# A change to a kernel

A Trainium2 kernel in raw Bass. Each change is traced through the code before it is run; then its result is given, and at the end why.

## The inputs

From the reference program:

~~~python
D_MODEL = 2048
BATCH = 1
SEQ = 1024
DEPTH = 1
DEC_BATCH = 1
DEC_SEQ = 64
PAST_LEN = 256
CHUNK = 64
E_POOL = 1024
N_POOL_GROUPS = 4
POOL_GROUP = E_POOL // N_POOL_GROUPS
POOL_WINDOWS = (2, 4, 8, 16)
POOL_BUF = max(POOL_WINDOWS) - 1
E_CONV = 1024
CONV_WIDTH = 3
CONV_BUF = CONV_WIDTH - 1
SPLIT_SIZES = (E_POOL, E_POOL, E_CONV, E_CONV, E_CONV, E_CONV, D_MODEL, D_MODEL)
IN_COLS = sum(SPLIT_SIZES)
SPLIT_IDX = tuple(int(i) for i in np.cumsum(SPLIT_SIZES)[:-1])
EPS = 1e-6
kernel_name = 'hybrid_pool_shortconv_gated_stream_step'
_drawn_inputs = setup_inputs
def setup_inputs(seed: int = 0) -> dict:
    key = jax.random.key(seed)
    ks = jax.random.split(key, 14)
    f32 = jnp.float32
    return {
        'x_prompt': jax.random.normal(ks[0], (BATCH, SEQ, D_MODEL), f32),
        'x_sample': jax.random.normal(ks[1], (DEC_BATCH, DEC_SEQ, D_MODEL), f32),
        'state_pool': jax.random.normal(ks[2], (DEPTH, DEC_BATCH, POOL_BUF, E_POOL), f32),
        'state_conv': jax.random.normal(ks[3], (DEPTH, DEC_BATCH, CONV_BUF, E_CONV), f32),
        'norm_g': 1.0 + 0.02 * jax.random.normal(ks[4], (DEPTH, D_MODEL), f32),
        'w_in': jax.random.normal(ks[5], (DEPTH, D_MODEL, IN_COLS), f32) * D_MODEL ** -0.5,
        'b_gate': 0.02 * jax.random.normal(ks[6], (DEPTH, 2 * D_MODEL), f32),
        'w_pool_mix': jax.random.normal(ks[7], (DEPTH, N_POOL_GROUPS, POOL_GROUP, POOL_GROUP), f32) * POOL_GROUP ** -0.5,
        'pool_scale': 1.0 + 0.02 * jax.random.normal(ks[8], (DEPTH, E_POOL), f32),
        'w_conv': jax.random.normal(ks[9], (DEPTH, CONV_WIDTH, E_CONV), f32) * CONV_WIDTH ** -0.5,
        'w_proj_pool': jax.random.normal(ks[10], (DEPTH, E_POOL, D_MODEL), f32) * E_POOL ** -0.5,
        'w_proj_conv': jax.random.normal(ks[11], (DEPTH, E_CONV, D_MODEL), f32) * E_CONV ** -0.5,
        'w_out': jax.random.normal(ks[12], (DEPTH, D_MODEL, D_MODEL), f32) * D_MODEL ** -0.5,
        'final_norm_g': 1.0 + 0.02 * jax.random.normal(ks[13], (D_MODEL,), f32),
    }
def setup_inputs(seed=0):
    import zlib
    import numpy as np
    out = dict(_drawn_inputs(seed))
    spreads = {}
    factors = {}
    for name, (base, spread) in spreads.items():
        noise = np.random.default_rng([zlib.crc32(name.encode()), seed]).standard_normal(out[name].shape)
        drawn = base * np.exp(spread * noise) if base else spread * noise
        out[name] = __import__('jax').numpy.asarray(drawn.astype(out[name].dtype))
    for name, factor in factors.items():
        out[name] = (out[name] * factor).astype(out[name].dtype)
    return out
~~~

## The kernel

This version passes the check below. Parts that the changes do not touch are left out, as marked.

~~~python
from contextlib import ExitStack
import concourse.bass as bass
from concourse import mybir
F32 = mybir.dt.float32
F32R = mybir.dt.float32r
ALU = mybir.AluOpType
ACT = mybir.ActivationFunctionType
P = 128
EPS = 1e-6
WINDOWS = (2, 4, 8, 16)
def bass_hybrid_stream_step(nc, x_prompt, x_sample, state_pool, state_conv, norm_g, w_in, b_gate,
                            w_pool_mix, pool_scale, w_conv, w_proj_pool, w_proj_conv, w_out,
# ... lines 13 to 16 left out
    E = w_proj_pool.shape[1]
# ... lines 18 to 20 left out
    GROUP = w_pool_mix.shape[2]
    HALO = POOL_BUF + CONV_BUF
    TOK = SEQ + DEC
    TH = TOK // 2
    HC = TH // 2
    TT = -(-TOK // P)
    KD = D // P
    KE = E // P
    KQ = 4
    NG = E // GROUP
    R = 4
# ... lines 32 to 36 left out
    NQ = 7
    TARGET = ((0, 0), (1, 1), (0, 1), (0, 1), (1, 1), (0, 0), (1, 0))
    XA, ZA, V, BG, CG, ZB, GA = (k * NG for k in range(7))
    GB = GA + 2 * NG
    ORDER, KIND = [], []
# ... lines 42 to 51 left out
    H0, H1, YA, YB, M0, M1 = range(6)
    SIZES = (NIN, NIN, NOUT, NOUT)
    FIRST = [sum(SIZES[:ph]) for ph in range(5)]
    NP = FIRST[4]
    CONV0 = 4 * NG
    GB0 = 8 * NG
# ... lines 58 to 61 left out
    NC = 2
    SLOT0 = NC * NQ - 4 * NC
    CLASSIC = ((0, 0), (1, 0), (2, 1), (3, 1), (0, 2), (1, 2), (2, 3), (3, 3))
    COUPLED = [FIRST[ph + 1] - 2 for ph in (H0, H1, YA, YB)]
    TURN = ((0, 0), (0, 1), (0, 2), (1, 0), (0, 3), (1, 1), (0, 4), (1, 2), (0, 5), (1, 3), (0, 6), (1, 4), (1, 5),
            (1, 6))
    TURN0 = ((0, 1), (0, 0), (1, 0), (0, 2), *TURN[4:])
# ... lines 69 to 71 left out
    QUAD0 = 6
    QUADS = range(QUAD0, COUPLED[H0], 2)
    L0, L1, L2, L3, L4, L5, L6 = range(NQ, 2 * NQ)
# ... lines 75 to 79 left out
    FIRST_LINK_TURN = ((0, 0), (0, L1), (0, 1), (0, L0), (0, 2), (0, 3), (0, L2), (0, 4), (0, L3), (1, 0), (0, L5),
                       (0, L4), (1, 2), (0, L6), (1, 4), (1, 1))
    LAST_LINK_TURN = ((0, 0), (0, L1), (0, 1), (0, L0), (0, 2), (0, Q0), (0, Q1), (0, L2), (0, Q2), (0, Q3), (0, 4),
# ... lines 83 to 101 stand in the diff
    NS = n_slots
    SLOT = {e: s for s, e in AT_SLOT.items()}
    def in_quad(g):
# ... lines 105 to 110 stand in the diff
        return LINKS[0] - 1 <= g <= LINKS[-1]
    def pair_of(s):
        return AT_SLOT[s] if s in AT_SLOT else divmod(s, NQ)
    def done_of(s):
        if s >= NC * NQ:
            return 8 * NC + s - NC * NQ + 1
        g, i = divmod(s - SLOT0, 4)
        return 8 * g + 4 + i + 1
    def split_of_slot(n):
        return n - SLOT0 + 1
    def sums_of(g, q):
        return SUM_COUNT[g, q]
# ... lines 123 to 127 left out
        elif a in LINKS:
# ... lines 129 to 132 left out
    def has_own_sum(n):
        return AT_SLOT[n][1] % NQ in (1, 2, 3, 4) and AT_SLOT[n] not in MOVED_SUMS
    SUM_COUNT, SUM_HOME = {}, {}
    ring_at = 0
# ... lines 137 to 144 stand in the diff
        if a in LINKS:
            SUM_HOME |= {(a, Q1): 0, (a, Q2): 0, (a, Q3): 2, (a, Q4): 2}
    RAW_BEFORE = {m: m - 3 for m in range(3, 2 * NP)}
# ... lines 148 to 152 left out
    RAW_BEFORE[2 * QUAD0 + 3] = 2 * QUAD0 - 1
    for a in QUADS:
        RAW_BEFORE[2 * a + 2] = 2 * a
# ... lines 156 to 161 stand in the diff
    RAW_X, RAW_Y = 3, 4
    RAW_TILE, RAW_COUNT = {}, {}
    for m in range(2 * NP):
# ... lines 165 to 167 left out
    def operands_of(ph, o):
        return NQ * (ph - 1) + o + 1
    ACT_Q = (0, 1, 2, 6)
    act_count, dve_count = {}, {}
# ... lines 172 to 190 left out
    def ring(g):
        ph = phase(g)
        if ph in (H0, H1):
            return (g - (ph == H1)) % 3
        return (g - FIRST[ph] + 1) % 2
# ... lines 196 to 209 left out
    with ExitStack() as ctx:
        def sem(name):
            return ctx.enter_context(nc.semaphore(name))
        def tile(name, shape, dt=F32):
            return ctx.enter_context(nc.sbuf_tensor(name, [P, *shape], dt))
        OPS_B = NQ * KQ * 2 * TH * 4
        PB_B = 2 * TOK * 4
        XE_N = POOL_BUF + SEQ + POOL_BUF + DEC
        U_N = CONV_BUF + SEQ + CONV_BUF + DEC
        XE_B = -(-2 * XE_N * 4 // 32) * 32
# ... lines 220 to 223 left out
        DS0 = WS0 + XE_B
# ... lines 225 to 233 left out
        def at(name, offset, shape, dt=F32):
            n = 4
            for k in shape:
                n *= k
            assert offset + n <= ARENA, name
            return nc.alloc_sbuf_tensor_at(name, [P, *shape], dt, offset=base + offset)
        ops = at("ops", 0, [NQ, KQ, 2, TH], F32R)
        ops_raw = [at(f"ops_raw{q}", q * KQ * 2 * TH * 4, [KQ, 2, TH]) for q in range(NQ)]
        pb = [at(f"pb{k}", PB0 + k * PB_B, [2, TOK]) for k in range(3)]
# ... lines 243 to 257 left out
        waiting = {ph: {o: at(f"waiting{ph}_{o}", WS0, [KQ, TH]) for o in (0, 6)} for ph in (H1, YA, YB)}
        T2_AT = ((DS0, DS0 + DS_B, WS0), (WS0 + DS_B, XE0, XE0 + DS_B))
        t2 = [[at(f"t2_{c}{i}", o, [2, 2, HC], F32R) for i, o in enumerate(T2_AT[c % 2])] for c in (0, 1, 2)]
# ... lines 261 to 266 stand in the diff
        xn = [at(f"xn{t}", place * OP_B + t0 * D * 4, [D])
              for t, (place, t0) in enumerate(((0, 0), (0, 1), (5, 0), (5, 1), (6, 0), (3, 0), (3, 1), (1, 0), (1, 1)))]
        h1raw = at("h1raw", 2 * OP_B, [3, KQ, TOK])
# ... lines 270 to 325 left out
        opq = {ph: nc.dram_tensor(f"opq{ph}", (P, 8, KQ, TH if ph < M0 else AH), F32, kind="Internal").ap()
               for ph in (H1, YA, YB, M0, M1)}
# ... lines 328 to 333 stand in the diff
        flat = [b[:, :, :].rearrange("p b n -> p (b n)") for b in ps]
        def in_couple(g):
            return g in COUPLED or g - 1 in COUPLED
        def bank(s):
            g, q = pair_of(s)
            if in_quad(g):
                x = (first_of(g) - QUAD0) // 2 % 2
                if q >= 2 * NQ:
# ... lines 342 to 347 stand in the diff
                other = third = 2 + g % 2
            if g - 1 in STARTS:
                chain = 3
            k = third if q in (1, 3) else other if q == 5 else chain
            if g < NC:
                k = (s - SLOT0) % 2
            return k
        def link_half(q):
            return 1 if q in (Q1, Q3, Q5) else 0
        def psum(s):
            q = pair_of(s)[1]
            if q >= 2 * NQ:
                return ps[2][:, link_half(q), 0:HC]
            return ps[bank(s)][:, :, 0:HC]
        def out_tile(g):
            return pb_first if g == 0 else pb_second if g == 1 else pb[ring(g)]
        def target(s):
            g, q = pair_of(s)
            c, th = TARGET[q]
            if g < NC:
                g, i = divmod(s - SLOT0, 4)
                th, c = divmod(i, 2)
            return out_tile(g)[:, c, th * TH:(th + 1) * TH].rearrange("p (b n) -> p b n", n=HC)
        def quad_target(s):
            a, q = AT_SLOT[s]
            b, half = TARGET[q - NQ]
            return out_tile(a + b)[:, :, half * HC:(half + 1) * HC]
# ... lines 375 to 379 left out
        def bank_halves(s):
            q = pair_of(s)[1]
            return [(2, link_half(q))] if q >= 2 * NQ else [(bank(s), 0), (bank(s), 1)]
        BANK_BEFORE, last_on = {}, {}
# ... lines 384 to 389 stand in the diff
        def b_block(c, j, k):
            return ops[:, SPLIT_OPS[c], 2 * j:2 * j + 2, :, k * HC:(k + 1) * HC]
        V_B, V_S, V_W = 0, 2 * KD, 2 * KD + KE
# ... lines 393 to 397 left out
        def per_channel(c):
            return vec[:, c:c + 1]
        def f32(a):
            return a.bitcast(F32)
# ... lines 402 to 421 left out
        h1_stored = sem("h1_stored")
        t_made = sem("t_made")
# ... lines 424 to 429 stand in the diff
        t2_kept = sem("t2_kept")
        b01_kept = sem("b01_kept")
        t4_landed = sem("t4_landed")
        b01_landed = sem("b01_landed")
        raw_landed = [sem(f"raw_landed{k}") for k in range(5)]
        s_made = sem("s_made")
        w_hi = sem("w_hi")
        w_lo = sem("w_lo")
        product_done = sem("product_done")
        act_drained = sem("act_drained")
        dve_drained = sem("dve_drained")
        ops_hi = sem("ops_hi")
        ops_lo = sem("ops_lo")
# ... lines 443 to 448 left out
        pb_landed = [sem(f"pb_landed{k}") for k in range(3)]
# ... lines 450 to 459 left out
        mix_done = sem("mix_done")
        za_sigmoid = sem("za_sigmoid")
        za_gated = sem("za_gated")
        ya_made = sem("ya_made")
# ... lines 464 to 471 left out
        gate_made = sem("gate_made")
# ... lines 473 to 576 left out
        block = ctx.enter_context(nc.Block())
# ... lines 578 to 589 left out
        for ph in (H1, YA, YB):
            b = COUPLED[ph - 1] + 1
            for o in range(NQ):
                s = BASE[b - 1] + {0: 1, 6: 7}[o] if o in waiting[ph] else SLOT[b, o] + 1
                LOADED.setdefault(s, []).append((ph, o))
        MERGED_AT = {}
        for g in range(FIRST[YA], NP - 1):
# ... lines 597 to 599 left out
                both = a + 9, a + 11
            elif in_couple(g):
# ... lines 602 to 609 stand in the diff
                STORED_AT[SLOT[a + 2, Q5] + 2] = a + 1
            else:
# ... lines 612 to 614 left out
        QUAD_LOADS = {BASE[QUAD0 - 1] + 4: (2 * QUAD0 + 3,)}
        for a in QUADS:
# ... lines 617 to 620 left out
            elif a + 2 in QUADS:
                at_slots = ((5, 2 * a + 2), (11, 2 * a + 4), (13, 2 * a + 7), (16, 2 * a + 5))
            else:
# ... lines 624 to 629 stand in the diff
        T2_AT_SLOT = {}
        for c in (0, 1):
            for k, o in enumerate(T2_OFF[c]):
# ... lines 633 to 635 left out
        PIECE_STEPS = (L1, L2, L4)
        PIECES = [(a, q) for a in QUADS[1:] for q in PIECE_STEPS]
# ... lines 638 to 663 left out
        USES = 8
# ... lines 665 to 726 left out
        FIRST_SUMS = ((T1, B12, B11), (T2, B22, T1), (T3, B22, B12), (T4, B21, T2))
# ... lines 728 to 739 left out
        landed_after, n_landed = {}, [0, 0, 0]
# ... lines 741 to 746 left out
        def wait_product_drained(eng, s):
            if s in act_count:
                eng.wait_ge(act_drained, act_count[s])
            if s in dve_count:
                eng.wait_ge(dve_drained, dve_count[s])
# ... lines 752 to 767 left out
        def _(sp):
            def load_weights(m):
                if m >= 2 * NP:
                    return
                if RAW_TILE[m] == RAW_X:
# ... lines 773 to 775 left out
                    if ph == H1:
                        sp.wait_ge(yb_made, 2 * NG)
                    if ph in (YA, YB):
                        wait_x_split(sp, ph - 1)
                elif RAW_TILE[m] == RAW_Y:
                    sp.wait_ge(product_done, done_of(SLOT[QUADS[-1], Q1]))
                elif m >= 3:
                    before = RAW_BEFORE[m]
                    g, h = divmod(before, 2)
                    if g < NC:
# ... lines 786 to 791 stand in the diff
                            sp.wait_ge(w_lo, split_of_slot(SLOT[g, L5]))
                        else:
                            sp.wait_ge(w_lo, split_of_slot(SLOT[g - 1, L6]))
                    elif in_quad(g):
                        if g in QUADS:
                            sp.wait_ge(w_lo, split_of_slot(SLOT[g, L5]))
                        else:
                            sp.wait_ge(w_lo, split_of_slot(SLOT[g - 1, L6]))
                            sp.wait_ge(s_made, sums_of(g, 3))
                    else:
                        sp.wait_ge(w_lo, split_of_slot(SLOT[g, 6]))
                sp.dma_start(raw_pair(m), weights_of(m // 2, m % 2)).then_inc(raw_landed[RAW_TILE[m]], 16)
            def load_pieces(a, q):
                n = PIECES.index((a, q))
                if n == 0:
                    sp.wait_ge(product_done, done_of(SLOT[QUAD0, L4]))
                    sp.wait_ge(pieces_stored, 96)
# ... lines 809 to 814 stand in the diff
                kind, i = (KIND[j - 3], (j - 3 - CONV0) // 4) if j >= 3 else (None, 0)
                if j < 3:
                    sp.wait_ge(pb_stored[ring(g)], stored_after[g - 4])
                elif kind == "xa":
                    sp.wait_ge(dve_drained, dve_count[SLOT[before, 6]])
# ... lines 820 to 926 left out
            for s in range(NC * NQ, NS):
# ... lines 928 to 934 left out
                if s == BASE[QUAD0]:
                    sp.wait_ge(product_done, done_of(SLOT[QUAD0 - 1, 6]))
                    sp.wait_ge(b01_kept, 48)
                    sp.wait_ge(t2_kept, 32)
                    for c in (0, 1):
# ... lines 940 to 945 stand in the diff
                    sp.dma_start(f32(b01(2)), kept_t[2]).then_inc(t4_third_landed, 16)
                if s == SLOT[QUADS[-1], Q6] + 1:
                    sp.wait_ge(product_done, done_of(SLOT[QUADS[-1], Q6]))
                    sp.dma_start(f32(b01(2)), kept_b[2]).then_inc(b01_third_landed, 16)
                if s == SLOT[QUADS[-1], L6] + 1:
# ... lines 951 to 957 stand in the diff
                if q == 0:
                    if ph == H1 and j < CONV0 and j % 4 == 1:
# ... lines 960 to 963 left out
                if r is not None and r >= 2:
                    i, c = NOUT - 1, {10: 0, 12: 1}.get(r, -1)
                if ph in (YA, YB) and 0 <= c < 2:
# ... lines 967 to 973 stand in the diff
                for e in LOADED.get(s, ()):
                    load_operand(*e)
# ... lines 976 to 978 left out
                if r == 4:
                    sp.wait_ge(product_done, done_of(SLOT[NP - 1, 0]))
                    load_t(0)
                if r == 6:
                    sp.wait_ge(product_done, done_of(SLOT[NP - 1, 1]))
# ... lines 984 to 1056 left out
        def _(pool):
# ... lines 1058 to 1169 left out
            for s in range(NC * NQ, NS):
# ... lines 1171 to 1181 left out
                    if ph == YA and j == 3:
                        store_states()
                if q == 4 and ph == H1 and CONV0 < j <= GB0 and (j - CONV0) % 4 == 0:
# ... lines 1185 to 1190 stand in the diff
                        pool.dma_start(kept_b[c], f32(b01(c))).then_inc(b01_kept, 16)
                for c in (0, 1):
                    for i in range(3):
                        if (c, 9 + i) in T2_AT_SLOT.get(s, ()):
                            pool.wait_ge(t2_made[c], 10 + i)
                            pool.dma_start(kept_p[i, :, c], f32(t2[c][i][:, :, :, :])).then_inc(pieces_stored, 16)
                for c in (0, 1, 2):
                    if (c, 7) in T2_AT_SLOT.get(s, ()):
                        pool.wait_ge(t2_made[c], 8)
                        pool.dma_start(kept_t[c], f32(t2[c][2][:, :, :, :])).then_inc(t2_kept, 16)
# ... lines 1201 to 1219 left out
        def _(pe):
            def terms(b, w_slot, operand, weights, halves, fresh):
                for w, half in ((hi, 0), (hi, 1), (lo, 0)):
                    if w is lo:
                        pe.wait_ge(w_lo, weights)
                    elif half == 0:
                        pe.wait_ge(w_hi, weights)
                    if w is hi and halves is not None:
                        pe.wait_ge((halves[0], halves[1])[half], halves[2])
                    for kt in range(KQ):
                        for c in (0, 1):
                            mm = nc.tensor.matmul(ps[b][:, c, 0:HC], w[:, w_slot, kt * P:(kt + 1) * P],
                                                  operand[:, kt, half, c * HC:(c + 1) * HC],
                                                  start=fresh and kt == 0 and w is hi and half == 0,
                                                  stop=kt == KQ - 1 and w is lo, skip_group_check=not fresh)
                mm.then_inc(product_done, 1)
# ... lines 1236 to 1265 left out
                      i in (0, 1, 4, 5))
            def quad_product(s):
                a, q = AT_SLOT[s]
# ... lines 1269 to 1275 stand in the diff
                        pe.wait_ge(t2_made[c], T2_STEPS - {L1: 2, L2: 1, L4: 0}[q])
                if (a, q) == (QUAD0, L6):
                    pe.wait_ge(t4_landed, 32)
                b = bank(s)
                for w, half in ((hi, 0), (hi, 1), (lo, 0)):
                    if w is lo:
                        pe.wait_ge(w_lo, split_of_slot(s))
                    elif half == 0:
                        pe.wait_ge(w_hi, split_of_slot(s))
# ... lines 1285 to 1291 stand in the diff
                                                  operand[:, kt, half, :],
                                                  start=i in (0, 1, 5) and kt == 0 and w is hi and half == 0,
                                                  stop=kt == 1 and w is lo, skip_group_check=i not in (0, 1, 5))
                mm.then_inc(product_done, 1)
            def link_product(s):
                a, q = AT_SLOT[s]
                i = q - 2 * NQ
                for before in BANK_BEFORE[s]:
                    wait_product_drained(pe, before)
# ... lines 1301 to 1314 left out
                mm.then_inc(product_done, 1)
            def product(s):
                g, q = AT_SLOT[s]
                ph, j = phase(g), g - FIRST[phase(g)]
                if ph == H0 and g > NC:
                    for before in BANK_BEFORE[s]:
                        wait_product_drained(pe, before)
                    if (g, q) == (QUADS[-1] + 1, 3):
# ... lines 1323 to 1328 stand in the diff
                if g == NC and q in (0, 1, 5):
                    if q == 0:
                        wait_product_drained(pe, NC * NQ - 2)
# ... lines 1332 to 1498 left out
        def _(act):
# ... lines 1500 to 1510 left out
            def quad_drain(s):
# ... lines 1512 to 1526 left out
                elif (g, q) == (a + 1, 0):
                    dst, src = target(s)[:, 0, :], psum(s)[:, 0, :]
# ... lines 1529 to 1534 stand in the diff
                    nc.scalar.copy(t2[c][i][:, :, 0, :], t2_raw[c][i][:, :, 1, :]).then_inc(t2_hi[c], 1)
            def drain(s):
# ... lines 1537 to 1847 left out
            for s in range(NC * NQ, NS):
                g, q = AT_SLOT[s]
                ph, j = phase(g), g - FIRST[phase(g)]
                drain(s - 1)
                split_hi(s + R - 1)
# ... lines 1853 to 1858 stand in the diff
                    input_sigmoid(INPUT_DONE[s], 1)
                if ph == H1:
                    input_post(j, q)
                if ph == YA and j == 2 and q == 4:
                    act.wait_ge(states_turned, 1)
                    nc.scalar.copy(so[0:2 * HALO, :], flat[3][0:2 * HALO, 0:E]).then_inc(states_copied, 1)
# ... lines 1865 to 1887 left out
        def _(dve):
# ... lines 1889 to 1894 left out
            def quad_weight_sum(a, q):
# ... lines 1896 to 1901 left out
                elif q == L3:
                    dve.wait_ge(s_made, sums_of(a, L2))
                    one, other, op = quad_block(a, 0, 1), quad_sum(a, L2), ALU.subtract
                else:
                    one, other, op = quad_block(a, 0, 0), quad_block(a, 1, 0), ALU.subtract
                nc.vector.tensor_tensor(quad_sum(a, q), one, other, op).then_inc(s_made, 1)
            def link_weight_sum(a, q):
                dve.wait_ge(s_made, sums_of(a, {Q1: 3, Q2: Q1, Q3: Q2, Q4: 3}[q]))
                if q == Q1:
                    one, other, op = link_block(a, 0), link_block(a, 1), ALU.add
                elif q == Q2:
                    one, other, op = link_sum(a, Q1), link_block(a - 1, 0), ALU.subtract
                elif q == Q3:
                    one, other, op = link_block(a - 1, 1), link_sum(a, Q2), ALU.subtract
                else:
                    one, other, op = link_block(a - 1, 0), link_block(a, 0), ALU.subtract
                nc.vector.tensor_tensor(link_sum(a, q), one, other, op).then_inc(s_made, 1)
            def weight_sum(n):
# ... lines 1920 to 1923 left out
                for e in LATER_SUMS.get(n, ()):
                    one_weight_sum(*e)
# ... lines 1926 to 1932 stand in the diff
                    read |= {(a, Q3): (a, 2), (a, 4): (a, Q3), (a, Q4): (a, 4)} if a == LINKS[-1] else                         {(a, 4): (a, 2), (a, Q3): (a, 4), (a, Q4): (a, Q3)}
                    if a - 2 in LINKS:
                        read[a, 3] = a - 2, Q6
                else:
                    read = {(a, L2): (a, L1), (a, L3): (a, L2), (a, L4): (a, L3), (a, 3): (a, 1), (a, 4): (a, 2),
                            (b, 1): (a, 3), (b, 2): (a, 4), (b, 4): (a, L4)}
                if (g, q) in read:
                    dve.wait_ge(w_lo, split_of_slot(SLOT[read[g, q]]))
                if (g, q) == (b, 1) and a in LINKS:
                    dve.wait_ge(s_made, sums_of(a, Q3))
# ... lines 1943 to 1949 stand in the diff
                if SUM_COUNT[g, q] == 4:
                    dve.wait_ge(w_lo, split_of_slot(NC * NQ + 1))
# ... lines 1952 to 1962 left out
                elif q == 2:
                    dve.wait_ge(s_made, sums_of(g, 1))
                    a, b, op = sb_of(g, 1), raw_block(g, 0, 0), ALU.subtract
                elif q == 3:
                    dve.wait_ge(s_made, sums_of(g, 2))
                    a, b, op = raw_block(g, 0, 1), sb_of(g, 2), ALU.subtract
# ... lines 1969 to 1974 stand in the diff
                b = a + 1
                after_act = {(a, 2): (a, 1), (a, 3): (a, 2), (a, L0): (a, 0), (a, L2): (a, 0), (a, 4): (a, L2),
# ... lines 1977 to 1997 left out
                each = nc.vector.tensor_tensor(own, own, src, ALU.add)
# ... lines 1999 to 2030 left out
            def t2_step(c, k):
# ... lines 2032 to 2034 left out
                def whole(block):
                    return f32(block[:, :, 0, :]), f32(block[:, :, 1, :])
# ... lines 2037 to 2057 left out
                if k == 2:
                    dst, one, other, op = t1, spare_a, t1, ALU.subtract
                if k == 3:
                    dst, (one, other), op = spare_b, whole(b_block(c, 1, 1)), ALU.add
                if k == 4:
                    dst, one, other, op = t_2, spare_b, t1, ALU.subtract
                if k == 5:
                    dst, (one, other), op = t3, whole(b_block(c, 1, 0)), ALU.add
                if k == 6:
                    dst, one, other, op = t3, t3, t_2, ALU.subtract
                if k == 8:
                    dst, one, other, op = t3, spare_b, spare_a, ALU.subtract
                if k == 7 or k >= 9:
                    i = 2 if k == 7 else k - 9
                    dst, one, other, op = t2[c][i][:, :, 1, :], t2_raw[c][i][:, :, 1, :], f32(t2[c][i][:, :, 0, :]), \
                        ALU.subtract
                nc.vector.tensor_tensor(dst, one, other, op).then_inc(t2_made[c], 1)
# ... lines 2075 to 2080 stand in the diff
                    return
                if in_quad(g):
                    quad_drain(s)
                    return
                c, th = TARGET[q]
                if is_partial(g):
                    if q == 0 and is_kept(g - 1):
                        dve.wait_ge(act_drained, act_count[SLOT[g - 1, 6]])
                        dve.wait_ge(dve_drained, dve_count[SLOT[g - 1, 5]])
# ... lines 2090 to 2096 left out
                if phase(g) == H1 and KIND[g - FIRST[H1]] == "xa" and q >= 3:
                    b = bank(s)
                    src = pb[ring(g)]
                    for k, b0, n in ((0, 0, HC), (1, 0, HC)) if th == 0 else \
# ... lines 2101 to 2103 left out
                        each = nc.vector.tensor_tensor(xe[:, c, e0:e0 + n], ps[b][:, k, b0:b0 + n],
# ... lines 2105 to 2566 left out
            for s in range(NC * NQ, NS):
# ... lines 2568 to 2570 left out
                if s in SPLIT and SPLIT[s][1] == NQ - 1:
                    operand_lo(*SPLIT[s])
                split_lo(s + R - 1)
# ... lines 2574 to 2579 stand in the diff
                    block_sums(SUMS_AT[s], (0, 1))
                if s - 1 in SUMS_AT:
                    block_sums(SUMS_AT[s - 1], (2, 3))
# ... lines 2583 to 2624 left out
~~~

## The check

Each version is built for the chip and then run in the instruction-level simulator with its race detector on. The run must end, and the outputs must be finite and agree with the reference within bounds. A version can fail by a data race, a semaphore race, a deadlock, NaN or inf, wrong values, a read of memory that it has not written, or a refusal by the build. The simulator fills memory that was never written with NaN and refuses most reads of bytes that still belong to an earlier tile.

## Change 1, to the kernel above

~~~diff
--- before.py
+++ after.py
@@ -83,19 +83,22 @@
                       (0, Q4), (0, Q5), (0, L3), (0, Q6), (1, 0), (0, L5), (0, L4), (1, 2), (1, 1), (0, L6), (1, 4),
                       (1, 3))
     LINKS = QUADS[2:]
+    GATE_QUADS = range(FIRST[H1] + GB0 + 2, COUPLED[H1], 2)
+    GATE_TURN = ((0, 0), (0, L0), (0, 1), (0, L1), (0, 2), (0, 3), (0, 4), (0, L2), (0, L3), (1, 0), (0, L5), (1, 1),
+                 (0, L4), (1, 2), (0, L6), (1, 3), (1, 4))
     QUAD_TURNS = {a: QUAD_TURN if a == QUAD0 else FIRST_LINK_TURN if a == QUAD0 + 2 else
                   LAST_LINK_TURN if a == QUADS[-1] else LINK_TURN for a in QUADS}
     assert (COUPLED[H0] - QUAD0) % 2 == 0
     AT_SLOT, BASE = {}, {}
     n_slots = NC * NQ
     for g in range(NC, NP):
-        if g - 1 in COUPLED or g - 1 in QUADS:
+        if g - 1 in COUPLED or g - 1 in QUADS or g - 1 in GATE_QUADS:
             continue
         if g - 1 in STARTS:
             BASE[g] = BASE[g - 1] + NQ
             continue
         BASE[g] = n_slots
-        for b, q in QUAD_TURNS[g] if g in QUADS else TURN0 if g == COUPLED[H0] else TURN if g in COUPLED else \
+        for b, q in GATE_TURN if g in GATE_QUADS else QUAD_TURNS[g] if g in QUADS else TURN0 if g == COUPLED[H0] else TURN if g in COUPLED else \
                 START_TURN if g in STARTS else ((0, q) for q in range(NQ)):
             AT_SLOT[n_slots] = (g + b, q)
             n_slots += 1
@@ -105,6 +108,8 @@
         return QUAD0 <= g < COUPLED[H0]
     def first_of(g):
         return g - (g - QUAD0) % 2
+    def in_gate_quad(g):
+        return GATE_QUADS[0] <= g < COUPLED[H1]
     def in_late_quad(g):
         return in_quad(g) and first_of(g) > QUAD0
     def is_linked(g):
@@ -137,8 +142,11 @@
     for s in range(NC * NQ, NS):
         for e in ([AT_SLOT[s]] if has_own_sum(s) else []) + LATER_SUMS.get(s, []):
             SUM_HOME[e] = ring_at % 3
-            ring_at = 2 if in_late_quad(e[0]) else ring_at + 1
+            ring_at = 2 if in_late_quad(e[0]) else 0 if in_gate_quad(e[0]) else ring_at + 1
             SUM_COUNT[e] = len(SUM_COUNT) + 1
+    for a in GATE_QUADS:
+        SUM_HOME |= {(a, 1): 0, (a, L1): 1, (a, 2): 2, (a, 3): 0, (a, 4): 2, (a, L2): 1, (a, L3): 1, (a, L4): 1,
+                     (a + 1, 1): 0, (a + 1, 2): 2, (a + 1, 3): 0, (a + 1, 4): 2}
     for a in QUADS[1:]:
         SUM_HOME |= {(a, 1): 0, (a, 2): 2, (a, 4): 2, (a + 1, 1): 0, (a + 1, 2): 2, (a + 1, 4): 1, (a + 1, 3): 3,
                      (a, 3): 4 if a in LINKS else 0, (a, L1): 1, (a, L2): 1, (a, L3): 1, (a, L4): 1}
@@ -156,6 +164,12 @@
         RAW_BEFORE[2 * a + 4] = 2 * a + 1
         RAW_BEFORE[2 * a + 5] = 2 * a + (2 if a == QUAD0 else 3)
         RAW_BEFORE[2 * a + (7 if a + 2 in QUADS else 6)] = 2 * a + (3 if a == QUAD0 else 2)
+    RAW_BEFORE[2 * GATE_QUADS[0] + 3] = 2 * GATE_QUADS[0] - 1
+    for a in GATE_QUADS:
+        RAW_BEFORE[2 * a + 2] = 2 * a
+        RAW_BEFORE[2 * a + 4] = 2 * a + 1
+        RAW_BEFORE[2 * a + 5] = 2 * a + 3
+        RAW_BEFORE[2 * a + (7 if a + 2 in GATE_QUADS else 6)] = 2 * a + 2
     COUPLE_H1 = 2 * COUPLED[H0] + 1
     del RAW_BEFORE[COUPLE_H1]
     RAW_BEFORE[COUPLE_H1 + 5] = COUPLE_H1 - 2
@@ -261,6 +275,8 @@
         t2_raw = [[at(f"t2_raw{c}{i}", o, [2, 2, HC]) for i, o in enumerate(T2_AT[c % 2])] for c in (0, 1, 2)]
         ta = at("ta", XE0, [2, 2, 2, HC], F32R)
         s3 = at("s3", WS0 + DS_B, [2, KQ * P])
+        tg = at("tg", DS0, [2, 2, 2, HC], F32R)
+        tg_raw = at("tg_raw", DS0, [2, 2, 2, HC])
         raw_y = at("raw_y", DS0, [2 * KQ * P])
         raw_x = {ph: at(f"raw_x{ph}", XE0, [2 * KQ * P]) for ph in (H0, H1, YA, YB)}
         OP_B = KQ * 2 * TH * 4
@@ -328,6 +344,9 @@
         raw_b = nc.dram_tensor("raw_b", (P, KD, DEC), F32, kind="Internal").ap()
         kept_b = nc.dram_tensor("kept_b", (3, P, 2, 2, HC), F32, kind="Internal").ap()
         kept_t = nc.dram_tensor("kept_t", (3, P, 2, 2, HC), F32, kind="Internal").ap()
+        kept_hb = nc.dram_tensor("kept_hb", (2, P, 2, 2, HC), F32, kind="Internal").ap()
+        kept_ht = nc.dram_tensor("kept_ht", (2, P, 2, 2, HC), F32, kind="Internal").ap()
+        kept_hp = nc.dram_tensor("kept_hp", (3, P, 2, 2, 2, HC), F32, kind="Internal").ap()
         kept_p = nc.dram_tensor("kept_p", (3, P, 2, 2, 2, HC), F32, kind="Internal").ap()
         low = nc.dram_tensor("low", (2, NQ, P, KQ, AH), F32, kind="Internal").ap()
         ps = [ctx.enter_context(nc.psum_tensor(f"ps{b}", [P, 2, 512], F32)) for b in range(4)]
@@ -342,6 +361,9 @@
                     return 2
                 if in_late_quad(g) and g != first_of(g) and not is_linked(g) and q in (1, 3):
                     return 1 - x
+                return {0: x, 2: x, 4: x, 1: 2, 3: 2, L0: 3, L2: 3, L4: 3, L6: 3, L1: 1 - x, L3: 1 - x, L5: 1 - x}[q]
+            if in_gate_quad(g):
+                x = (first_of(g) - GATE_QUADS[0]) // 2 % 2
                 return {0: x, 2: x, 4: x, 1: 2, 3: 2, L0: 3, L2: 3, L4: 3, L6: 3, L1: 1 - x, L3: 1 - x, L5: 1 - x}[q]
             chain, other, third = g % 2, 1 - g % 2, 2
             if in_couple(g):
@@ -384,6 +406,10 @@
         for s in range(NC * NQ, SLOT[COUPLED[H0] + 1, 6] + 1):
             BANK_BEFORE[s] = sorted({last_on[k] for k in bank_halves(s) if k in last_on})
             last_on |= {k: s for k in bank_halves(s)}
+        last_on = {}
+        for s in range(SLOT[GATE_QUADS[0] - 2, 0], SLOT[COUPLED[H1] + 1, 6] + 1):
+            BANK_BEFORE[s] = sorted({last_on[k] for k in bank_halves(s) if k in last_on})
+            last_on |= {k: s for k in bank_halves(s)}
         SPLIT_OPS = (5, 6, 3)
         def b01(c):
             return ops[:, SPLIT_OPS[c], 0:2, :, HC:TH]
@@ -424,6 +450,8 @@
         t2_made = [sem(f"t2_made{c}") for c in range(3)]
         t2_hi = [sem(f"t2_hi{c}") for c in range(3)]
         pieces_stored = sem("pieces_stored")
+        th_made = sem("th_made")
+        th_hi = sem("th_hi")
         ta_landed = sem("ta_landed")
         t4_third_landed = sem("t4_third_landed")
         b01_third_landed = sem("b01_third_landed")
@@ -602,8 +630,12 @@
                 both = a + 13, a + 15
             for c in range(2):
                 MERGED_AT[both[c]] = (g, c)
-        INPUT_DONE = {SLOT[g, 6] + 1: g - FIRST[H1] for g in range(FIRST[H1], FIRST[YA])}
-        STORED_AT = {SLOT[g, 6] + 1: g for g in range(NC, NP - 2) if not in_quad(g)}
+        INPUT_DONE = {SLOT[g, 6] + 1: g - FIRST[H1] for g in range(FIRST[H1], FIRST[YA]) if not in_gate_quad(g)}
+        STORED_AT = {SLOT[g, 6] + 1: g for g in range(NC, NP - 2) if not in_quad(g) and not in_gate_quad(g)}
+        GATES_AT = {}
+        for a in GATE_QUADS:
+            GATES_AT |= {BASE[a] + 12: a, SLOT[a + 1, 4] + 2: a + 1}
+            STORED_AT |= {BASE[a] + 13: a, SLOT[a + 1, 4] + 3: a + 1}
         for a in QUADS:
             STORED_AT[SLOT[a, Q6 if a in LINKS else L5] + 2] = a
             if a + 2 in LINKS:
@@ -624,6 +656,28 @@
                 at_slots = ((7, 2 * a + 2), (9, 2 * a + 5), (16, 2 * a + 4), (17, 2 * a + 6), (20, 2 * a + 7))
             for k, m in at_slots:
                 QUAD_LOADS[BASE[a] + k] = (m,)
+        for a in GATE_QUADS:
+            for k, m in ((3, 2 * a + 2), (9, 2 * a + 4), (12, 2 * a + 5), (13, 2 * a + (7 if a + 2 in GATE_QUADS else 6))):
+                QUAD_LOADS[BASE[a] + k] = (m,)
+        QUAD_LOADS[BASE[GATE_QUADS[0] - 1] + 4] = (2 * GATE_QUADS[0] + 3,)
+        QUAD_LOADS[SLOT[COUPLED[H1] - 1, 4]] = (2 * COUPLED[H1] + 3,)
+        GATE_STEPS = (L1, L2, L4)
+        GATE_PIECES = [(a, q) for a in GATE_QUADS for q in GATE_STEPS]
+        GATE_PIECE_AT = {}
+        for a, q in GATE_PIECES:
+            if q != L1:
+                GATE_PIECE_AT[SLOT[a, L1 if q == L2 else L2] + 1] = (a, q)
+            else:
+                GATE_PIECE_AT[BASE[GATE_QUADS[0] - 1] + 3 if a == GATE_QUADS[0] else SLOT[a - 2, L4] + 2] = (a, q)
+        TH_AT = BASE[FIRST[H1] + CONV0 + 2]
+        TH_STEP_AT, TH_ROUND_AT, TH_STORE_AT = {}, {}, {}
+        for c in (0, 1):
+            for k, o in enumerate((0, 1, 2, 3, 4, 5, 7, 12, 13, 14, 17, 19)):
+                TH_STEP_AT[TH_AT + 26 * c + o] = (c, k)
+            for k, o in enumerate((6, 11, 16, 18)):
+                TH_ROUND_AT[TH_AT + 26 * c + o] = (c, k)
+            for k, o in enumerate((8, 13, 18, 20)):
+                TH_STORE_AT[TH_AT + 26 * c + o] = (c, k)
         T2_STEPS = 12
         t2_at = BASE[NC]
         T2_OFF = ((11, 13, 14, 15, 18, 20, 21, 22, 25, 26, 27, 28), (21, 21, 22, 22, 23, 23, 24, 25, 28, 29, 30, 32))
@@ -786,6 +840,13 @@
                         sp.wait_ge(w_lo, 4 * g + 2 * h + 2)
                     elif h == 0:
                         sp.wait_ge(s_made, sums_of(g, 4))
+                    elif in_gate_quad(g):
+                        if g in GATE_QUADS:
+                            sp.wait_ge(s_made, sums_of(g, L4))
+                            sp.wait_ge(w_lo, split_of_slot(SLOT[g, L5]))
+                        else:
+                            sp.wait_ge(s_made, sums_of(g, 3))
+                            sp.wait_ge(w_lo, split_of_slot(SLOT[g - 1, L6]))
                     elif in_late_quad(g):
                         if g in QUADS:
                             sp.wait_ge(s_made, sums_of(g, L4))
@@ -809,6 +870,13 @@
                 else:
                     sp.wait_ge(product_done, done_of(SLOT[PIECES[n - 1]]))
                 sp.dma_start(f32(ta[:, :, :, :, :]), kept_p[PIECE_STEPS.index(q)]).then_inc(ta_landed, 16)
+            def load_gate_pieces(a, q):
+                n = GATE_PIECES.index((a, q))
+                if n == 0:
+                    sp.wait_ge(pieces_stored, 96 + 128)
+                else:
+                    sp.wait_ge(product_done, done_of(SLOT[GATE_PIECES[n - 1]]))
+                sp.dma_start(f32(tg[:, :, :, :, :]), kept_hp[GATE_STEPS.index(q)]).then_inc(ta_landed, 16)
             def load_partial(g):
                 j = position(g)
                 before = g - 3
@@ -940,6 +1008,17 @@
                         sp.dma_start(f32(b01(c)), kept_t[c]).then_inc(t4_landed, 16)
                 if s in PIECE_AT:
                     load_pieces(*PIECE_AT[s])
+                if s in GATE_PIECE_AT:
+                    load_gate_pieces(*GATE_PIECE_AT[s])
+                if s == BASE[GATE_QUADS[0]] + 2:
+                    sp.wait_ge(product_done, done_of(SLOT[GATE_QUADS[0] - 1, 6]))
+                    sp.wait_ge(b01_kept, 48 + 32)
+                    for c in (0, 1):
+                        sp.dma_start(f32(b01(c)), kept_ht[c]).then_inc(t4_landed, 16)
+                if s == SLOT[GATE_QUADS[-1], L6] + 1:
+                    sp.wait_ge(product_done, done_of(SLOT[GATE_QUADS[-1], L6]))
+                    for c in (0, 1):
+                        sp.dma_start(f32(b01(c)), kept_hb[c]).then_inc(b01_landed, 16)
                 if s == BASE[LINKS[0]] + 3:
                     sp.wait_ge(product_done, done_of(SLOT[QUAD0 + 2, 3]))
                     sp.wait_ge(t2_kept, 48)
@@ -951,7 +1030,7 @@
                     sp.wait_ge(product_done, done_of(SLOT[QUADS[-1], L6]))
                     for c in (0, 1):
                         sp.dma_start(f32(b01(c)), kept_b[c]).then_inc(b01_landed, 16)
-                if q == 0 and r is None and not in_quad(g):
+                if q == 0 and r is None and not in_quad(g) and not in_gate_quad(g):
                     load_weights(2 * g + 3)
                 if r in (3, 8, 9):
                     load_weights(2 * a + {3: 4, 8: 5, 9: 6}[r])
@@ -967,7 +1046,7 @@
                     load_gate((ph - YA) * NOUT + i, c)
                     if ph == YB:
                         load_first_branch(i, c)
-                if q == 4 and r is None and not in_quad(g) and g + 1 != QUAD0:
+                if q == 4 and r is None and not in_quad(g) and not in_gate_quad(g) and g + 1 not in (QUAD0, GATE_QUADS[0]):
                     load_weights(2 * g + 4)
                     if g + 1 in COUPLED:
                         load_weights(2 * g + 5)
@@ -1185,6 +1264,15 @@
                     store_pair(g - 1)
                 if s - 1 in SUMS_AT and ph == H0:
                     store_sums(SUMS_AT[s - 1])
+                if s == TH_AT:
+                    pool.wait_ge(ops_lo, operands_of(H1, 6))
+                    for c in (0, 1):
+                        pool.dma_start(kept_hb[c], f32(b01(c))).then_inc(b01_kept, 16)
+                if s in TH_STORE_AT:
+                    c, k = TH_STORE_AT[s]
+                    pool.wait_ge(th_made, T2_STEPS * c + (7, 8, 11, 12)[k])
+                    dst = (kept_hp[2, :, c], kept_hp[0, :, c], kept_ht[c], kept_hp[1, :, c])[k]
+                    pool.dma_start(dst, f32(tg[:, 0 if k == 3 else 1, :, :, :])).then_inc(pieces_stored, 16)
                 if s == BASE[QUAD0 - 1]:
                     pool.wait_ge(first_lo, NF)
                     for c in (0, 1, 2):
@@ -1269,7 +1357,13 @@
                 i = q - NQ
                 for before in BANK_BEFORE[s]:
                     wait_product_drained(pe, before)
-                if a > QUAD0 and q in PIECE_STEPS:
+                if a in GATE_QUADS and q in GATE_STEPS:
+                    pe.wait_ge(ta_landed, 16 * (len(PIECES) + GATE_PIECES.index((a, q)) + 1))
+                if (a, q) == (GATE_QUADS[0], L0):
+                    pe.wait_ge(ya_made, 4 * NG)
+                if (a, q) == (GATE_QUADS[0], L6):
+                    pe.wait_ge(t4_landed, 32 + 32)
+                if a in QUADS[1:] and q in PIECE_STEPS:
                     pe.wait_ge(ta_landed, 16 * PIECES.index((a, q)) + 16)
                 if a == QUAD0 and q in (L1, L2, L4):
                     for c in (0, 1):
@@ -1285,7 +1379,7 @@
                     for kt in range(2):
                         for c in (0, 1):
                             k = 2 * kt + c
-                            t = t2[c] if a == QUAD0 else [ta[:, c, :, :, :]] * 3
+                            t = t2[c] if a == QUAD0 else [(tg if a in GATE_QUADS else ta)[:, c, :, :, :]] * 3
                             operand = (b_block(c, 0, 0), t[0], t[1], b_block(c, 1, 1), t[2],
                                        b_block(c, 1, 0), b01(c))[i]
                             mm = nc.tensor.matmul(ps[b][:, c, 0:HC], w[:, s % R, k * P:(k + 1) * P],
@@ -1323,6 +1417,13 @@
                         pe.wait_ge(b01_third_landed, 16)
                     if (g, q) == (COUPLED[H0], 5):
                         pe.wait_ge(b01_landed, 32)
+                    terms(bank(s), s % R, ops[:, q], split_of_slot(s), None, q in (0, 1, 5))
+                    return
+                if GATE_QUADS[0] <= g < FIRST[YA]:
+                    for before in BANK_BEFORE[s]:
+                        wait_product_drained(pe, before)
+                    if (g, q) == (COUPLED[H1], 5):
+                        pe.wait_ge(b01_landed, 32 + 32)
                     terms(bank(s), s % R, ops[:, q], split_of_slot(s), None, q in (0, 1, 5))
                     return
                 after_couple = g - 2 in COUPLED
@@ -1529,6 +1630,19 @@
                 else:
                     dst, src = target(s), psum(s)
                 nc.scalar.copy(dst, src).then_inc(act_drained, 1)
+            def th_round(c, k):
+                act.wait_ge(th_made, T2_STEPS * c + (6, 7, 10, 11)[k])
+                if k in (1, 2):
+                    act.wait_ge(pieces_stored, 96 + 64 * c + 16 * k)
+                piece = 0 if k == 3 else 1
+                src = (tg_raw[:, 1, :, 1, :], tg_raw[:, 0, :, 0, :], tg_raw[:, 0, :, 0, :], tg_raw[:, 0, :, 1, :])[k]
+                nc.scalar.copy(tg[:, piece, :, 0, :], src).then_inc(th_hi, 1)
+            def gate_sigmoid(g):
+                for c in range(2):
+                    i = 2 * (ORDER[g - FIRST[H1]] - GA) + c
+                    act.wait_ge(dve_drained, dve_count[SLOT[(g, L5) if g in GATE_QUADS else (g, 4)]])
+                    own = pb[ring(g)][:, c, :]
+                    nc.scalar.activation(own, own, ACT.Sigmoid, bias=per_channel(V_B + i)).then_inc(gate_made, 1)
             def t2_round(c, k):
                 for i in (2,) if k == 7 else (0, 1, 2):
                     act.wait_ge(t2_made[c], 7 if k == 7 else 9)
@@ -1853,6 +1967,10 @@
                 for c, k in T2_AT_SLOT.get(s, ()):
                     if k in (7, 9):
                         t2_round(c, k)
+                if s in TH_ROUND_AT:
+                    th_round(*TH_ROUND_AT[s])
+                if s in GATES_AT:
+                    gate_sigmoid(GATES_AT[s])
                 if ph == H1 and q == 6:
                     input_sigmoid(j, 0)
                 if s in INPUT_DONE:
@@ -1926,7 +2044,12 @@
             def wait_sum_read(g, q):
                 a = first_of(g)
                 b = a + 1
-                if a in LINKS:
+                if a in GATE_QUADS:
+                    read = {(a, 1): (a - 1, 3), (a, 2): (a - 1, 4), (a, L2): (a, L1), (a, L3): (a, L2), (a, L4): (a, L3),
+                            (a, 3): (a, 1), (a, 4): (a, 2), (b, 1): (a, 3), (b, 2): (a, 4), (b, 3): (b, 1),
+                            (b, 4): (b, 2)}
+                    read[a, L1] = (a - 2, L4) if a - 2 in GATE_QUADS else (a - 1, 4)
+                elif a in LINKS:
                     read = {(a, L2): (a, L1), (a, L3): (a, L2), (a, L4): (a, L3), (a, Q1): (a, 1), (a, Q2): (a, Q1),
                             (b, 1): (a, Q2), (b, 2): (a, Q4), (b, 3): (a, Q5), (b, 4): (a, L4),
                             (a, 1): (a - 1, 1), (a, 2): (a - 1, 2), (a, L1): (a - 1, 4)}
@@ -1943,7 +2066,7 @@
                 if (g, q) == (a, 2) and a in LINKS:
                     dve.wait_ge(s_made, sums_of(a - 1, 3))
             def one_weight_sum(g, q):
-                if in_late_quad(g):
+                if in_late_quad(g) or in_gate_quad(g):
                     wait_sum_read(g, q)
                 if SUM_COUNT[g, q] == 1:
                     dve.wait_ge(x_turned, len(TURNS))
@@ -1969,6 +2092,51 @@
                 else:
                     a, b, op = raw_block(g, 0, 0), raw_block(g, 1, 0), ALU.subtract
                 nc.vector.tensor_tensor(sb_of(g, q), a, b, op).then_inc(s_made, 1)
+            def gate_quad_drain(s):
+                g, q = AT_SLOT[s]
+                a = first_of(g)
+                b = a + 1
+                after = {(a, L0): [(a, 0)], (a, L2): [(a, 0), (a, 4)], (a, 3): [(a, 2)], (a, 4): [(a, 1), (a, L0)],
+                         (a, L3): [(a, L2)], (a, L5): [(a, 4), (a, L0)], (b, 0): [(a, L1)], (a, L4): [(b, 0)],
+                         (a, L6): [(b, 0)], (b, 3): [(b, 2)], (b, 4): [(b, 1), (a, L6), (a, L4)]}
+                if s == BASE[a]:
+                    dve.wait_ge(pb_landed[ring(a)], landed_after[a])
+                if q == L1:
+                    dve.wait_ge(pb_landed[ring(b)], landed_after[b])
+                for e in after.get((g, q), ()):
+                    dve.wait_ge(dve_drained, dve_count[SLOT[e]])
+                dve.wait_ge(product_done, done_of(s))
+                own = quad_target(s) if q >= NQ else target(s)
+                each = nc.vector.tensor_tensor(own, own, psum(s), ALU.add)
+                if q == 4:
+                    own = out_tile(g)[:, 1, 0:TH].rearrange("p (b n) -> p b n", n=HC)
+                    each = nc.vector.tensor_tensor(own, own, psum(s), ALU.add)
+                each.then_inc(dve_drained, 1)
+            def th_step(c, k):
+                p0, p1 = tg_raw[:, 0, :, 0, :], tg_raw[:, 0, :, 1, :]
+                q0, q1 = tg_raw[:, 1, :, 0, :], tg_raw[:, 1, :, 1, :]
+                def whole(block):
+                    return f32(block[:, :, 0, :]), f32(block[:, :, 1, :]), ALU.add
+                n = T2_STEPS * c
+                if k == 0:
+                    if c == 0:
+                        dve.wait_ge(mix_done, 4 * NG)
+                    else:
+                        dve.wait_ge(pieces_stored, 96 + 64)
+                if k in (2, 4, 5, 8, 9):
+                    dve.wait_ge(th_made, n + k)
+                if k in (6, 7, 10, 11):
+                    dve.wait_ge(th_hi, 4 * c + (6, 7, 10, 11).index(k) + 1)
+                dst, one, other, op = {
+                    0: lambda: (q0, *whole(b01(c))), 1: lambda: (p0, *whole(b_block(c, 0, 0))),
+                    2: lambda: (p0, q0, p0, ALU.subtract), 3: lambda: (q1, *whole(b_block(c, 1, 1))),
+                    4: lambda: (p1, q1, p0, ALU.subtract), 5: lambda: (q1, q1, q0, ALU.subtract),
+                    6: lambda: (tg[:, 1, :, 1, :], q1, f32(tg[:, 1, :, 0, :]), ALU.subtract),
+                    7: lambda: (tg[:, 1, :, 1, :], p0, f32(tg[:, 1, :, 0, :]), ALU.subtract),
+                    8: lambda: (p0, *whole(b_block(c, 1, 0))), 9: lambda: (p0, p0, p1, ALU.subtract),
+                    10: lambda: (tg[:, 1, :, 1, :], p0, f32(tg[:, 1, :, 0, :]), ALU.subtract),
+                    11: lambda: (tg[:, 0, :, 1, :], p1, f32(tg[:, 0, :, 0, :]), ALU.subtract)}[k]()
+                nc.vector.tensor_tensor(dst, one, other, op).then_inc(th_made, 1)
             def late_quad_drain(s):
                 g, q = AT_SLOT[s]
                 a = first_of(g)
@@ -2075,6 +2243,9 @@
             def drain(s):
                 g, q = pair_of(s)
                 if s not in dve_count:
+                    return
+                if in_gate_quad(g):
+                    gate_quad_drain(s)
                     return
                 if in_late_quad(g):
                     late_quad_drain(s)
@@ -2574,6 +2745,8 @@
                 weight_sum(s + R)
                 for e in T2_AT_SLOT.get(s, ()):
                     t2_step(*e)
+                if s in TH_STEP_AT:
+                    th_step(*TH_STEP_AT[s])
                 if ph == H1:
                     input_post(j, q)
                 if s in SUMS_AT:
~~~

### Trace

1. Hunks in order.
- Slot table: `GATE_QUADS`, `GATE_TURN` and 17-slot entries.
- Weight-sum homes, and `RAW_BEFORE` for the raw tiles.
- `tg`/`tg_raw` at `DS0`; DRAM `kept_hb`, `kept_ht`, `kept_hp`.
- PSUM banks, and a second `BANK_BEFORE` range.
- Semaphores `th_made`, `th_hi`.
- Tables `INPUT_DONE`, `STORED_AT`, `GATES_AT`, `QUAD_LOADS`, `GATE_PIECE_AT`, `TH_*`.
- SP: weight waits, piece loads, T4 and b01 reloads.
- Pool: stores of b01 and the pieces.
- PE: gate waits, operand `tg`, a branch for groups up to `FIRST[YA]`.
- ACT: `th_round`, `gate_sigmoid`.
- DVE: `wait_sum_read`, `gate_quad_drain`, `th_step`.

2. Numbers. E=1024 gives NG=4. The eight splits make 40 groups, so FIRST[H1]=40, COUPLED[H1]=78 and `GATE_QUADS` = range(74, 78, 2) = 74, 76. TOK=1088, TH=544, HC=272. `GATE_TURN` has 17 entries: 0..4 for both groups and L0..L6. BASE is absent for 75 and 77; the added lines use only BASE of 58, 73, 74 and 76.

3. Raw tiles. Name A, B, C for the holders of 146, 147, 148. Then 149→A, 151→B (after 147), 150→C (after 148), 152→A, 153→B, 155→C (after 150), 154→A (after 152), 156→B, 157→C (after 155), 158→A (after 154). Each tile sees rising m, so counts taken in m order agree with issue order. Loads: 151 at BASE[73]+4; 150, 152, 153, 155 at offsets 3, 9, 12, 13; then 154, 156, 157, 158; and 159 at (77,4). None is missing or doubled. The chain past 158 rests partly on left-out lines.

4. Can SP block on those waits? For 152, `before` is (74,1): the sum of L4 (slot 12) is made at offset 8 and the lo split of L5 (slot 10) at offset 7, while SP asks at 9. For 153, sum (75,3) and the split of L6 both come at offset 11, asked at 12. For 155, sum (75,4) comes at 12, asked at 13. Sum (76,1), made at offset 15, finds 152 and 153 requested. No cycle appears.

5. Sum homes at entry. After the late quads `ring_at` is 2. Groups 38..73 make 144 sums, so (73,4) has home (2+143)%3=1 and (73,3) home 0. `(a, 1): (a - 1, 3)` protects home 0, `read[a, L1]` protects home 1, and (a,2) waits for (73,4), later than (73,2) in home 2. Inside, (a,3) waits (a,1), (b,1) waits (a,3), (b,3) waits (b,1), and L1..L4 chain in home 1. These match.

6. Homes at exit. (78,1) gets home 0, last used by (77,3) at slot 15. The wait for an ordinary sum is in left-out lines. The lo split of slot 15 is issued by DVE at offset 12 and the new sum at 14. That split has taken its hi part, and the Trainium skill's PSUM page gives VectorE's queue as strict FIFO. That alone is not a completion claim, so a small doubt stays.

7. `th_step` for c=0. k0 q0=B01; k1 p0=B00; k2 p0=B01-B00 (T1); k3 q1=B11; k4 p1=B11-T1 (T2); k5 q1=B11-B01 (T3). Round 0 waits 6 and rounds q1 into q0's place; k6 waits `th_hi` 1 and leaves lo in q1. Store 0 waits 7 and fills `kept_hp[2]`, the L4 piece. Round 1 waits `pieces_stored` 112, so piece 1 is free; k7 makes T1's lo; store 1 fills index 0, for L1. k8 waits 8 before it replaces p0; k9 gives B10-T2 (T4). Round 2 waits 128; store 2 fills `kept_ht`. Round 3 waits 11 and writes over p0, which k10 has read; k11 and store 3 fill index 1, for L2. Signs agree with `t2_step`.

8. For c=1, k0 waits 96+64, all four stores. Its rounds wait 176 and 192. Only store 2 and store 3 can be in flight together, and the next waits ask for both. Last offset is 26+20=46 from BASE[58], near group 64, well before 73.

9. Reloads. The first piece load waits 96+128, so every DRAM piece, T4 included, has landed before SP issues it; T4's load comes later on SP and also waits product (73,6) and `b01_kept` 80. L6 waits `t4_landed` 64. Later pieces wait the preceding reader's product. b01 returns after (76,L6), and (78,5) waits 64; operand 6 is read later in `TURN`. Who else uses `DS0`? `mix_done` at 4*NG guards the first write; conv-time use is not printed.

10. Drains. (a,0) writes (0,0) and L0 waits for it. (a,4) adds to (1,1) and (1,0), waiting for (a,1) and L0. L2 waits (a,0) and (a,4); L3 waits L2; L5 waits L0 and (a,4). For b, L1 precedes (b,0), L4 and L6 wait (b,0), and (b,4) waits (b,1), L6, L4. Since q6's product is replaced, the chain goes into (1,0) with q4: correct algebra.

11. PSUM banks. For 74 x=0: chain bank 0, 1 and 3 in bank 2, odd L in bank 1, even L in bank 3. `BANK_BEFORE` starts at 72 and reaches 79, covering entry and the couple. Older mixing uses are met by `ya_made` 16; its increments are left out, though `mix_done` is waited on at the same 4*NG.

12. Gate epilogue. `gate_sigmoid(a)` waits L5's drain, the last for a; for b it waits (b,4), the last. Bias indices step 2 per group. Stores follow one slot later, and ring reuse three groups on finds them issued: 77 reuses 74's buffer, stored at offset 13, needed at BASE[76]+3.

13. Weighing. No printed line shows a fault. The riskiest new access is the reuse of `tg` as scratch and then as streamed operand; `pieces_stored` 96+128 and `done_of(SLOT[GATE_PIECES[n - 1]])` close it. Residual doubt is a race in the hidden home or `DS0` use, or a hang on the `ya_made` count. The forecast is that the version passes.

Verdict before the run: it passes the check (chance of passing: 69 in 100).

### Result

The version passed the check. It also gave the right result on a Trainium2 chip.

## Why change 1 passed

A near version deadlocked:

~~~text
DeadlockException: Deadlock detected!
simulate(): machine quiescent with 13 timeline(s) still parked — deadlock:
  Core 0: SP waits for DVE, DVE waits for SP.
  Core 0: SP is stuck at I-818 (DMACopy, kernel.py:863): s_made (Sem151) is 435 and must be >= 437. DVE I-31054 (TensorTensor, kernel.py:2093) would add 1, but DVE is stuck at it; 68 more instructions would add to it.
  Core 0: DVE is stuck at I-31054 (TensorTensor, kernel.py:2093): raw_landed3 (Sem149) is 16 and must be >= 32. SP I-896 (DMACopy, kernel.py:863) would add 16, but comes 45 instructions after I-818, where SP is stuck; 1 more instruction would add to it.
[cut]
~~~

From that version to this one:

~~~diff
--- before.py
+++ after.py
@@ -661,4 +661,5 @@
                 QUAD_LOADS[BASE[a] + k] = (m,)
         QUAD_LOADS[BASE[GATE_QUADS[0] - 1] + 4] = (2 * GATE_QUADS[0] + 3,)
+        QUAD_LOADS[SLOT[COUPLED[H1] - 1, 4]] = (2 * COUPLED[H1] + 3,)
         GATE_STEPS = (L1, L2, L4)
         GATE_PIECES = [(a, q) for a in GATE_QUADS for q in GATE_STEPS]
~~~

The easiest break is a weight load lost when the gate groups leave the ordinary schedule. Before the change, at q == 4 of group 77, SP issued `load_weights(2 * g + 4)` and, because 78 is in `COUPLED`, `load_weights(2 * g + 5)`, which is m = 159. The new `not in_gate_quad(g)` switches that branch off for 77. Load 158 returns through the gate table's offset 13. The coupled turn's own loads are 160, 161 and 162, so 159 comes back only through `QUAD_LOADS[SLOT[COUPLED[H1] - 1, 4]] = (2 * COUPLED[H1] + 3,)`.

The near version lacks that line. Its DVE waits for `raw_landed3` at 32 and finds 16. Index 3 is `RAW_X`, and `raw_x` exists for H0, H1, YA and YB. H0 gave 16, H1's load is missing, and the two remaining increments (I-896 and one more) fit YA and YB. SP issues in program order and is parked at I-818 on `s_made` 437 while it is 435, so neither can be reached. That 159 is H1's `RAW_X` load is likely: the `RAW_TILE` assignment is left out, but the one-line difference and the counts fit it. The deciding rule comes from code and message: a landing wait on a load that SP issues needs that load ahead, in SP's order, of any SP wait that the waiting engine can meet only after its landing wait.

The trace in hindsight. Step 3 decided it: it counts 149 to 159 and places 159 at (77,4), exactly the load the near version lacks. It did not say that the old q == 4 branch used to supply 159, nor that the load lands in the extra raw tile. Step 13 ranked `tg` as the riskiest access instead, so the real risk was closed by a count and not recognised. Step 4's timing recounts correctly: L4's sum at offset 8, L5's lo split at 7, (75,3) at 11, (75,4) at 12. Steps 3, 6, 9 and 11 left doubts on hidden lines: the chain past 158, the sum home at exit, earlier use of `DS0`, and `ya_made`. The simulator run raised none of them, and the chip run gave the right result.

To carry over. When a change exempts some groups from a branch that issues loads, list every load that branch made, including the extra one for the following group, and find the line that issues each one now.
